# A change to a kernel

A Trainium2 kernel in raw Bass. Each change is traced through the code before it is run; then its result is given, and at the end why.

## The inputs

From the reference program:

~~~python
D_MODEL = 1024
BATCH = 1
SEQ = 512
DEPTH = 2
HEAD_DIM = 64
MLA_HEADS = 6
MLA_NOPE = 64
MLA_ROPE = 32
MLA_V = 64
MLA_Q_LORA = 256
MLA_KV_LORA = 128
NSA_HEADS = 6
NSA_KV_HEADS = 2
NSA_GROUP = NSA_HEADS // NSA_KV_HEADS
NSA_BRANCHES = 3
CMP_LEN = 32
CMP_STRIDE = 16
CMP_HIDDEN = 128
SEL_LEN = 64
SEL_TOPK = 16
WINDOW = 512
SB_HEADS = 4
D_MIX = MLA_HEADS * MLA_V + NSA_HEADS * HEAD_DIM + SB_HEADS * HEAD_DIM
D_FF = 2816
ROPE_THETA = 500000.0
PARTIAL_ROT = HEAD_DIM // 4
Q_BLOCK = 128
EPS = 1e-6
NEG_INF = -1e30
FORCE_SCORE = 1e4
NSA_KV_W = NSA_KV_HEADS * HEAD_DIM
IN_WIDTHS = (MLA_Q_LORA, MLA_KV_LORA, MLA_ROPE,
             NSA_HEADS * HEAD_DIM,
             NSA_KV_W, NSA_KV_W, NSA_KV_W, NSA_KV_W, NSA_KV_W, NSA_KV_W,
             NSA_HEADS * NSA_BRANCHES,
             SB_HEADS * HEAD_DIM, SB_HEADS * HEAD_DIM, SB_HEADS * HEAD_DIM)
D_IN = sum(IN_WIDTHS)
DEPTH_2 = 1
CHUNK = 128
GM_GROUPS = 8
GM_GROUP_DIM = 64
WINDOW_2 = 128
Q_HEADS = 8
def setup_inputs(seed=0):
    out = dict(first_inputs(seed))
    for name, value in second_inputs(seed + 1).items():
        if name != "x":
            out[name + "_2"] = value
    return out
def setup_inputs(seed=0):
    import zlib
    import numpy as np
    out = dict(_drawn_inputs(seed))
    spreads = {}
    factors = {'mla_q_norm': 5.514,
     'mla_kv_norm': 4.479,
     'nsa_gate_bias': 4.326,
     'nsa_cmp_pos_k': 8.0,
     'ffn2_norm': 2.926,
     'attn_norm_g_2': 3.288,
     'gm_v_norm_g_2': 6.896,
     'gm_b_spatial_2': 6.128,
     'attn_sinks_2': 61.112,
     'ffn_norm_g_2': 2.679,
     'router_group_b_2': 3.308,
     'router_expert_b_2': 32.913}
    for name, (base, spread) in spreads.items():
        noise = np.random.default_rng([zlib.crc32(name.encode()), seed]).standard_normal(out[name].shape)
        drawn = base * np.exp(spread * noise) if base else spread * noise
        out[name] = __import__('jax').numpy.asarray(drawn.astype(out[name].dtype))
    for name, factor in factors.items():
        out[name] = (out[name] * factor).astype(out[name].dtype)
    return out
~~~

## The kernel

This version passes the check below. Parts that the changes do not touch are left out, as marked.

~~~python
from contextlib import ExitStack
import numpy as np
import concourse.bass as bass
from concourse import mybir
ALU = mybir.AluOpType
ACT = mybir.ActivationFunctionType
AX = mybir.AxisListType
F32 = mybir.dt.float32
P = 128
S = 512
D = 1024
KC = D // P
TB = S // P
# ... lines 14 to 17 left out
FS = 256
GC = 0.7978845608028654
HD = 64
C_CQ, C_CKV, C_KR, C_NQ, C_KC, C_VC, C_KS, C_VS, C_KW, C_VW, C_G, C_SQ, C_SK, C_SV, C_END = (
    int(v) for v in np.cumsum([0, 256, 128, 32, 384, 128, 128, 128, 128, 128, 128, 18, 256, 256, 256]))
_CONST = {}
_CN = 0
for _name, _n in (("ident", 128), ("ones", 128), ("negones", 128), ("negtri", 128), ("causal", 128),
# ... lines 26 to 32 stand in the diff
    t = np.zeros((P, _CN), np.float32)
    def put(name, a):
        a = np.asarray(a, np.float32)
        t[:a.shape[0], _CONST[name][0]:_CONST[name][0] + a.shape[1]] = a
    r = np.arange(P)
# ... lines 38 to 65 left out
    put("desc4", np.tile(4.0 - np.arange(4), (P, 1)))
    put("desc16", np.tile(16.0 - np.arange(16), (P, 1)))
# ... lines 68 to 73 left out
    nf = np.maximum(dist, 1).astype(np.float32)
    large = 16 + (np.log(nf / np.float32(16)) / np.float32(np.log(8.0)) * np.float32(16)).astype(np.int32)
    bucket = np.where(dist < 16, dist, np.minimum(large, 31))
    rows = np.zeros((32, 384), np.float32)
    for j in range(384):
# ... lines 79 to 84 stand in the diff
    [("cq", 0, 0, "act"), ("cq", 1, 0, "act"), ("ckv", 0, 1, "act"), ("kr", 0, 1, "act")]
    + [("nq", 0, 2, "act"), ("nq", 1, 2, "act"), ("nq", 2, 3, "act"), ("kc", 0, 3, "act")]
    + [("vc", 0, 4, "act"), ("ks", 0, 4, "act"), ("vs", 0, 5, "act"), ("kw", 0, 5, "act")]
# ... lines 88 to 105 left out
NSL = D_FF // FS
# ... lines 107 to 121 left out
UNITS = []
# ... lines 123 to 125 left out
        for _b in br:
            UNITS.append((_kind, _h, _i, _b, _b == br[0], _b == br[-1]))
NU = len(UNITS)
# ... lines 129 to 135 stand in the diff
        up_step(i * 2 + 1, 1)
        down_step(i * 2, 0, False)
        up_step(i * 2 + 2, 0)
# ... lines 139 to 143 left out
def build(nc, a, out):
    with ExitStack() as ctx:
        def sb(name, shape):
            return ctx.enter_context(nc.sbuf_tensor(name, shape, F32))
        def sem(name):
            return ctx.enter_context(nc.semaphore(name))
        const = sb("const", [P, _CN])
        def cst(name, rows=P, lo=0, hi=None):
            c0, c1 = _CONST[name]
            return const[0:rows, c0 + lo:(c1 if hi is None else c0 + hi)]
        ident = cst("ident")
        x_T = sb("x_T", [P, KC, S])
        h_T = sb("h_T", [P, KC, S])
        o_T = sb("o_T", [P, KC, S])
        slot = [sb(f"weights{s}", [P, 2048]) for s in range(3)]
        hid = sb("hid", [P, 4, S])
        et = sb("exp_tile", [P, 2, S])
        rt = sb("recip_tile", [P, S])
        lora = sb("lora", [P, 4, S])
        rstd = sb("rstd", [P, S])
        arena = sb("arena", [P, 18000])
        probs = sb("probs", [P, 3, S])
        probs_T = sb("probs_T", [P, 2, S])
# ... lines 167 to 180 left out
        sinks = sb("sinks", [P, 8])
        rel = sb("rel", [32, 8])
        bs = sb("bs", [8, P])
        rw = sb("rw", [P, KC, 20])
        rb = sb("rb", [P, 20])
# ... lines 186 to 192 stand in the diff
            n = int(np.prod(dims))
            v = arena[:, off[0]:off[0] + n]
# ... lines 195 to 207 left out
        sv = view(TB, 256)
# ... lines 209 to 217 left out
        sig_b = o_T
        bias_t = view(8, 256)
        gv = view(S)
        ab_T = view(8, S)
        assert off[0] <= 18000, off[0]
# ... lines 223 to 229 stand in the diff
        sb_bank = [score[0:3], [score[3], turn[0], turn[1]]]
        sb_a = [lora, probs]
        sb_e = q6
        def sb_cols(t, j, lo, hi):
            b, o = SB_PLACE[j]
# ... lines 235 to 241 stand in the diff
        small_loaded = sem("small_loaded")
        acc_full = sem("acc_full")
        acc_free = [sem(f"acc_free{i}") for i in range(2)]
        x_final = sem("x_final")
        squared = sem("squared")
# ... lines 247 to 250 left out
        gu_full = sem("gu_full")
        sig_ready = sem("sig_ready")
        hid_done = sem("hid_done")
# ... lines 254 to 289 left out
        rel_stored = sem("rel_stored")
        bias_loaded = sem("bias_loaded")
# ... lines 292 to 299 stand in the diff
            return l * per_layer + n
        B1, BM, B2 = 0, T_FF, T_FF + T_MIX
        F1, FM, F2 = 0, T_FF, T_FF + T_MIX - NHD
        TG = 4 * NSL
        def full_at(l, base, n):
            return at(l, TLF, base + n + 1)
        def mix_full(l, n):
            return full_at(l, FM, n if n <= T_LIN else n - NHD)
        def free_at(l, base, n):
            return at(l, TL // 2, base // 2 + n // 2 + 1)
        def gu_at(l, base, n):
            return at(l, TG, base + n + 1)
# ... lines 312 to 324 left out
        x_gate = a["expert_w_gate_2"].rearrange("a e (c p) f -> (a e) p c f", p=P)
        x_up = a["expert_w_up_2"].rearrange("a e (c p) f -> (a e) p c f", p=P)
        x_down = a["expert_w_down_2"].rearrange("a e (c p) f -> (a e) p c f", p=P)
        def s3(s, c, n):
            return slot[s][:, 0:c * n].rearrange("p (c n) -> p c n", n=n)
        SECOND = ([("u", 0), ("u", 256), ("v", 0), ("v", 256), ("q", 0), ("q", 256), ("kv", 0)]
# ... lines 331 to 333 left out
        SEC_DMAS = [4 if n == "q" else 1 for n, _ in SECOND]
        NSEC = len(SECOND)
        SEC_T = ([("u", c, c // 2) for c in range(4)]
# ... lines 337 to 339 left out
                 + [("wst", b, None) for b in range(2)]
                 + [("sv", c, None) for c in range(4)]
                 + [("swa", h, None) for h in range(8)]
# ... lines 343 to 349 stand in the diff
        LAST2 = {ld: j for j, (_, _, ld) in enumerate(SEC_T) if ld is not None}
# ... lines 351 to 357 stand in the diff
            sp.dma_start(const[:, :], a["const"]).then_inc(params_loaded, 16)
            sp.dma_start(x_in, x_tok).then_inc(x_loaded, 16)
            with nc.allow_non_contiguous_dma(reason="small parameter vectors, once"):
                for i, name in enumerate(("ffn1_norm", "mix_norm", "ffn2_norm")):
# ... lines 362 to 375 left out
                sp.dma_start(gbias[:, :, :],
                             a["nsa_gate_bias"].partition_broadcast(P)).then_inc(params_loaded, 16)
                sp.dma_start(sinks[:, :],
                             a["attn_sinks_2"][0].partition_broadcast(P)).then_inc(params_loaded, 16)
                sp.dma_start(rel[:, :], a["rel_bias_2"]).then_inc(params_loaded, 16)
                sp.dma_start(bs[:, :], a["gm_b_spatial_2"][0]).then_inc(params_loaded, 16)
                sp.dma_start(rb[:, 0:4], a["router_group_b_2"][0].partition_broadcast(P)).then_inc(params_loaded, 16)
                sp.dma_start(rb[:, 4:20], a["router_expert_b_2"][0].rearrange("g e -> (g e)")
                             .partition_broadcast(P)).then_inc(params_loaded, 16)
# ... lines 385 to 390 left out
            def ffn(l, ph):
                gub, fb = ph * 2 * NSL, (F1, F2)[ph]
# ... lines 393 to 472 left out
            sp.wait_ge(x_final, KC * 3 * DEPTH)
            sp.dma_start(ws_n, a["gm_w_spatial_2"][0].rearrange("g t s -> t g s")).then_inc(ws_loaded, 16)
            sp.dma_start(gv, a["gm_v_norm_g_2"][0].partition_broadcast(P)).then_inc(ws_loaded, 16)
            for n, (name, c0) in enumerate(SECOND):
                s = n % 3
                if n < 2:
                    sp.wait_ge(gu_full, gu_at(L, 0, 0))
                elif n == 2:
                    sp.wait_ge(acc_full, full_at(L, 0, 0))
                else:
                    sp.wait_ge(acc_full, full_at(L, 0, full2(LAST2[n - 3] + 1)))
                if name == "q":
                    for c in range(2):
                        for g in range(2):
                            h = c0 // 128 + c + 4 * g
                            sp.dma_start(s3(s, KC, 256)[:, :, 128 * c + 64 * g:128 * c + 64 * g + 64],
                                         w_in2[:, :, 1024 + HD * h:1024 + HD * h + HD]).then_inc(w_loaded[s], 16)
                elif name in ("pa", "pb"):
                    sp.dma_start(s3(s, 4, 512), (w_pa if name == "pa" else w_pb)[:, :, c0:c0 + 512]
                                 ).then_inc(w_loaded[s], 16)
                elif name == "wo":
                    sp.dma_start(s3(s, KC, 256), w_out2[:, :, c0:c0 + 256]).then_inc(w_loaded[s], 16)
                else:
                    first = {"u": 0, "v": 512, "kv": 1536, "gate": 1792}[name]
                    sp.dma_start(s3(s, KC, 256), w_in2[:, :, first + c0:first + c0 + 256]
                                 ).then_inc(w_loaded[s], 16)
                if n == 6:
                    sp.wait_ge(relrow_ready, 1)
                    sp.dma_start(rel_dram, rrow.unsqueeze(1).broadcast_to([8, P, 384])).then_inc(rel_stored, 16)
# ... lines 502 to 536 stand in the diff
            sp.wait_ge(y_stored, 16 * TB)
        N_PARAMS = 16 * (1 + 3 * DEPTH + 4 + 2 * DEPTH + 11)
        L = DEPTH
        OUT_HEADS = [("mla", h) for h in range(6)] + [("nsa", h) for h in range(6)]
        ROPES = ([(q6[0:96, h, :], "mla", ("uq", h)) for h in range(6)]
# ... lines 542 to 561 left out
        def taken(eng, l, base, n):
            eng.wait_ge(acc_free[n % 2], free_at(l, base, n + 2))
        def unit_info(n):
            kind, h, i, br, first, last = UNITS[n]
# ... lines 566 to 598 left out
        def _(pe):
            mm = nc.tensor.matmul
            def acc_wait(l, base, n):
                pe.wait_ge(acc_free[n % 2], free_at(l, base, n))
                return acc[n % 2]
            def slot_wait(s, l, n_dmas):
                pe.wait_ge(w_loaded[s], at(l, 16 * SLOT_DMAS[s], 16 * n_dmas))
            def norm(k):
                pe.wait_ge(summed, k + 1)
# ... lines 608 to 614 stand in the diff
                        for w in range(2):
                            if c == 0:
                                slot_wait(w, l, dma_base[w] + sl + 1)
                            for kc in range(KC):
                                if isinstance(sl, int) and sl + c + w == 0:
                                    pe.wait_ge(h_ready, k * KC + kc + 1)
                                m = mm(score[2 * w + c][:, :], s3(w, KC, FS)[:, kc, c * P:(c + 1) * P],
                                       h_T[:, kc, :], start=kc == 0, stop=kc == KC - 1)
                        m.then_inc(gu_full, 1)
                def down(sl, par, last):
                    slot_wait(2, l, dma_base[2] + sl + 1)
                    pe.wait_ge(hid_done, at(l, TG, gub + sl * 2 + 4))
                    for c in range(KC):
                        pe.wait_ge(acc_free[c % 2], at(l, TL // 2, free_base // 2 + sl * (KC // 2) + c // 2 + 1))
                        for j in range(2):
                            m = mm(acc[c % 2][:, :], s3(2, 2, D)[:, j, c * P:(c + 1) * P],
                                   hid[:, 2 * par + j, :], start=j == 0, stop=j == 1)
                        m.then_inc(acc_full, 1)
                run_slices(pe, n, up, down)
# ... lines 634 to 684 left out
            def mix(l):
                for n, (name, i, ld, who) in enumerate(MIX):
# ... lines 687 to 738 left out
                    elif name == "rope":
                        t, kind, _ = ROPES[i]
# ... lines 741 to 751 left out
                    elif name in ("xs_k", "xs_v"):
                        src = nk[:, 0 if name == "xs_k" else 3, :]
                        pick = cst("ident", lo=i * HD, hi=(i + 1) * HD)
# ... lines 755 to 789 left out
                def sb_values(h):
                    r = slice((h % 2) * HD, (h % 2) * HD + HD)
                    ps = acc_wait(l, BM, T_LIN + NHD + h)
# ... lines 793 to 796 left out
                    m.then_inc(acc_full, 1)
# ... lines 798 to 807 left out
                for c in range(KC):
                    ld = W_OUT0 + c // 2
                    slot_wait(ld % 3, l, NSL + sum(MIX_DMAS[ld % 3:ld + 1:3]))
                    ps = acc_wait(l, BM, T_HEAD + c)
                    linear(ps, ld % 3, 256, (c % 2) * P, P, o_T, KC).then_inc(acc_full, 1)
            pe.sem_inc(acc_free[0], 1)
            pe.sem_inc(acc_free[1], 1)
# ... lines 815 to 820 stand in the diff
                if c >= 2:
                    pe.wait_ge(x_final, c - 1)
                for b in range(TB):
                    m = nc.tensor.transpose(turn[c % 2][:, b * P:(b + 1) * P], x_in[:, b, c * P:(c + 1) * P], ident)
                m.then_inc(xt_full, 1)
            pe.wait_ge(x_final, KC)
# ... lines 827 to 838 left out
            for n, (name, i, ld) in enumerate(SEC_T):
                if ld is not None:
                    s = ld % 3
                    slot_wait(s, L, sum(SEC_DMAS[s:ld + 1:3]))
# ... lines 843 to 854 left out
                if (name, i) == ("pa", 0):
                    taken(pe, L, 0, T2["swa", 6])
                    taken(pe, L, 0, T2["swa", 7])
                if (name, i) == ("wo", 0):
                    pe.wait_ge(merged_ready, KC)
# ... lines 860 to 867 stand in the diff
                elif name == "v":
                    m = by_token(ps, s, 256, 0, 256, (2 * (i % 2), 2 * (i % 2) + 1))
                elif name == "k":
                    m = linear(ps, s, 256, 0, P, h_T, KC)
# ... lines 872 to 884 left out
                elif name in ("pa", "pb"):
                    m = linear(ps, s, 512, (i % 4) * P, P, ab_T if name == "pa" else ab_T[:, 4:8, :], 4)
                elif name == "wo":
                    m = linear(ps, s, 256, (i % 2) * P, P, sig_a, KC)
                elif name == "route":
                    for b in range(TB):
# ... lines 891 to 901 stand in the diff
                if n >= 2:
                    pe.wait_ge(y_ready, n - 1)
                for c in range(4):
                    m = nc.tensor.transpose(turn[n % 2][:, c * P:(c + 1) * P],
# ... lines 906 to 908 left out
        def _(act):
            fn = nc.scalar.activation
            def norm(k):
                for c in range(KC):
                    act.wait_ge(x_final, k * KC + c + 1)
                    fn(h_T[:, c, :], x_T[:, c, :], ACT.Square).then_inc(squared, 1)
# ... lines 915 to 917 left out
                fn(rstd[:, :], rstd[:, :], ACT.Exp, scale=-0.5).then_inc(rstd_ready, 1)
            def slices(l, gub, n):
                def up(sl, par):
                    for c in range(2):
                        act.wait_ge(gu_full, gu_at(l, gub, sl * 2 + c + 1))
                        fn(et[:, c, :], score[c][:, :], ACT.Exp, scale=-1.0).then_inc(sig_ready, 1)
                run_slices(act, n, up, lambda *x: None)
            def attend(l, per, u0, n_units, info, fr, fbase, head0, dest, sink):
                def exps(n):
                    u = info(n)
                    w, st = u["w"], n % 4
                    act.wait_ge(max_ready, at(l, per, u0 + n + 1))
                    if n >= 3 and not sink:
                        act.wait_ge(t_full, at(l, per, u0 + n - 2))
# ... lines 932 to 1031 left out
            for n, (name, i, ld) in enumerate(SEC_T):
                if name in ("u", "v", "q", "k", "vtok", "gate"):
                    act.wait_ge(acc_full, full_at(L, 0, full2(n + 1)))
# ... lines 1035 to 1037 left out
                    elif name == "v":
                        b, hf = i % 2, i // 2
# ... lines 1040 to 1049 left out
                    m.then_inc(acc_free[n % 2], 1)
                if name == "gate" and i < 8:
                    act.wait_ge(gelu_pre, 2 * L + i + 1)
                    fn(probs[:, i % 2, :], probs[:, i % 2, :], ACT.Exp, scale=-2 * GC).then_inc(gelu_exp, 1)
                if name == "gate" and i == 10:
                    act.wait_ge(ln_pre, 1)
                    fn(lnst[:, 2, :], lnst[:, 1, :], ACT.Ln, scale=1.0 / 512, bias=eps[:, :])
                    act.drain()
                    fn(lnst[:, 3, :], lnst[:, 2, :], ACT.Exp, scale=-0.5).then_inc(ln_rstd, 1)
                if (name, i) == ("swa", 0):
# ... lines 1060 to 1070 stand in the diff
                fn(y_out[:, n // 2, (n % 2) * S:(n % 2 + 1) * S], turn[n % 2][:, :], ACT.Copy).then_inc(y_ready, 1)
        @block.vector
        def _(dve):
            V = nc.vector
            def norm(k, dest=h_T):
                dve.wait_ge(rstd_ready, k + 1)
                for c in range(KC):
                    V.scalar_tensor_tensor(dest[:, c, :], x_T[:, c, :], gains[:, bass.ds(k, 1), c:c + 1][:, 0, :],
                                           rstd[:, :], ALU.mult, ALU.mult).then_inc(h_ready, 1)
                    if dest is x_T:
                        dve.drain().then_inc(x_final, 1)
                        square_sum(k + 1, c - 1)
            def square_sum(k, c):
                if 1 <= c < KC - 1:
                    dve.wait_ge(squared, k * KC + c + 1)
# ... lines 1086 to 1092 stand in the diff
                        V.tensor_scalar(et[:, c, :], et[:, c, :], 1.0, None, ALU.add)
                        dve.drain()
                        V.reciprocal(rt[:, :], et[:, c, :])
# ... lines 1096 to 1106 stand in the diff
                    for c in range(KC):
                        dve.wait_ge(acc_full, full_at(l, base, sl * KC + c + 1))
                        V.scalar_tensor_tensor(x_T[:, c, :], acc[c % 2][:, :], coef, x_T[:, c, :],
                                               ALU.mult, ALU.add).then_inc(acc_free[c % 2], 1)
                        if last:
                            dve.drain().then_inc(x_final, 1)
                            square_sum(k, c - 1)
                def step(sl, par):
                    up(sl, par, (0,))
                    down(sl - 1, 1 - par, False)
                    up(sl, par, (1,))
                up(0, 0)
                with dve.Fori(0, (n - 1) // 2) as i:
                    step(i * 2 + 1, 1)
                    step(i * 2 + 2, 0)
                if n % 2 == 0:
                    step(n - 1, 1)
                down(n - 1, (n - 1) % 2, True)
            def attend(l, per, u0, n_units, info, sink):
                def maxima(n):
# ... lines 1127 to 1129 left out
                    dve.wait_ge(s_full, at(l, per, u0 + n + 1))
                    if sink:
                        if n >= 3:
                            dve.wait_ge(t_full, at(l, per, u0 + n - 2))
# ... lines 1134 to 1179 left out
            def mix(l):
                for n, (name, i, ld, who) in enumerate(MIX):
# ... lines 1182 to 1202 left out
                    elif name == "rope":
                        t, kind, _ = ROPES[i]
# ... lines 1205 to 1271 left out
            def route(n, ps):
                V.tensor_tensor(lg[:, :, :], ps[:, 0:80].rearrange("p (b g) -> p b g", g=20),
                                rb[:, :].unsqueeze(1).broadcast_to([P, TB, 20]), ALU.add
                                ).then_inc(acc_free[n % 2], 1)
# ... lines 1276 to 1286 left out
                first_max(rx[:, 5, :, :], 2, rx[:, 6, :, :], "desc16", 16, 3, rx[:, 7, :, :])
                V.tensor_scalar(rx[:, 8, :, :], rx[:, 7, :, :], NEG, None, ALU.mult)
                dve.drain()
# ... lines 1290 to 1295 stand in the diff
                V.tensor_reduce(rx[:, 12, :, 6:7], rx[:, 1, :, 0:4], AX.X, ALU.add)
                dve.wait_ge(route_exp, 2)
                V.tensor_scalar(rx[:, 12, :, 7:8], rx[:, 11, :, 0:1], 1.0, None, ALU.add)
# ... lines 1299 to 1308 left out
                V.tensor_tensor(comb[:, :, :], rx[:, 6, :, :], rx[:, 8, :, :], ALU.add).then_inc(comb_done, 1)
            V.memset(eps[:, :], EPS).then_inc(eps_ready, 1)
            dve.wait_ge(params_loaded, N_PARAMS)
            for c in range(KC):
                dve.wait_ge(xt_full, c + 1)
                V.tensor_copy(x_T[:, c, :], turn[c % 2][:, :]).then_inc(x_final, 1)
# ... lines 1315 to 1326 left out
            V.tensor_tensor(rrow, turn[0][0:8, 0:384], cst("window_row", rows=8), ALU.add).then_inc(relrow_ready, 1)
# ... lines 1328 to 1358 left out
            for b in range(TB):
                m = V.scalar_tensor_tensor(vtok[:, b, :], vtok[:, b, :], lnst[:, 3, b:b + 1], gv, ALU.mult, ALU.mult)
# ... lines 1361 to 1367 stand in the diff
                    t = (sig_a if i < 8 else sig_b)[:, i % 8, :]
                    V.tensor_scalar(t, t, 1.0, None, ALU.add)
                    dve.drain()
                    V.reciprocal(t, t)
                elif name == "wst":
                    V.tensor_tensor(ws_T[:, 4 * i:4 * i + 4, :], ps[:, :].rearrange("p (g t) -> p g t", t=P),
                                    cst("tril").unsqueeze(1).broadcast_to([P, 4, P]), ALU.mult
                                    ).then_inc(acc_free[n % 2], 1)
                elif name == "sv":
                    V.tensor_tensor(ab_T[:, i, :], ps[:, :], u_T[:, i, :], ALU.mult).then_inc(acc_free[n % 2], 1)
# ... lines 1378 to 1380 left out
                elif name == "pa":
                    V.tensor_tensor(sig_a[:, i, :], ps[:, :], sig_a[:, i, :], ALU.mult).then_inc(acc_free[n % 2], 1)
                elif name == "pb":
                    dve.drain()
                    V.tensor_tensor(rt[:, :], ps[:, :], sig_b[:, i, :], ALU.mult).then_inc(acc_free[n % 2], 1)
                    dve.drain()
                    V.tensor_tensor(sig_a[:, i, :], sig_a[:, i, :], rt[:, :], ALU.add).then_inc(merged_ready, 1)
                elif name == "wo":
                    V.tensor_tensor(x_T[:, i, :], ps[:, :], x_T[:, i, :], ALU.add).then_inc(acc_free[n % 2], 1)
                    dve.drain().then_inc(x_final, 1)
                    square_sum(3 * L + 2, i - 1)
                    if i == KC - 1:
# ... lines 1393 to 1401 stand in the diff
    from concourse.bass_utils import run_bass_kernel_spmd as run
    nc = bacc.Bacc("TRN2", target_bir_lowering=False, num_devices=1)
# ... lines 1404 to 1413 left out
~~~

## The check

Each version is built for the chip and then run in the instruction-level simulator with its race detector on. The run must end, and the outputs must be finite and agree with the reference within bounds. A version can fail by a data race, a semaphore race, a deadlock, NaN or inf, wrong values, a read of memory that it has not written, or a refusal by the build. The simulator fills memory that was never written with NaN and refuses most reads of bytes that still belong to an earlier tile.

## Change 1, to the kernel above

~~~diff
--- before.py
+++ after.py
@@ -26,7 +26,7 @@
                   ("strict", 128), ("tril", 128), ("r_mla", 96), ("r_nsa", 128), ("cos_mla", 512),
                   ("sin_mla", 512), ("cos_nsa", 512), ("sin_nsa", 512), ("cmp_mask", 4 * 31),
                   ("cmp_valid", 4), ("desc4", 4), ("desc16", 16), ("group_rows", 4 * 128),
-                  ("bucket_rows", 384), ("window_row", 384)):
+                  ("bucket_rows", 384), ("window_row", 384), ("iota", 512), ("slot_number", 4)):
     _CONST[_name] = (_CN, _CN + _n)
     _CN += _n
 def constant_table():
@@ -79,6 +79,8 @@
         if ok[j]:
             rows[bucket[j], j] = 1.0
     put("bucket_rows", rows)
+    put("iota", np.tile(np.arange(S), (P, 1)))
+    put("slot_number", r[:, None] + P * np.arange(S // P)[None, :])
     put("window_row", np.tile(np.where(ok, 0.0, NEG), (8, 1)))
     return t
 MIX = (
@@ -129,7 +131,7 @@
 NSA_HALF = lambda h: (h // 3, h % 3)
 SWA_UNITS = [(h, i) for h in range(8) for i in range(TB)]
 NX = 16
-MOE_SLICES = NX * 2
+XF = 512
 def run_slices(eng, n, up_step, down_step):
     up_step(0, 0)
     with eng.Fori(0, (n - 1) // 2) as i:
@@ -186,7 +188,10 @@
         lg = sb("lg", [P, TB, 20])
         rx = sb("rx", [P, 14, TB, 16])
         comb = sb("comb", [P, TB, 16])
-        comb_T = sb("comb_T", [16, S])
+        member = sb("member", [P, TB, 16])
+        rank = sb("rank", [P, TB, 16])
+        passes = sb("passes", [P, 2])
+        n_passes = ctx.enter_context(nc.sbuf_tensor("n_passes", [P, 1], mybir.dt.int32))
         eps = sb("eps", [P, 1])
         off = [0]
         def view(*dims):
@@ -223,7 +228,18 @@
         ws_T = lora[:, 0:2, :].rearrange("p a (b c) -> p (a b) c", c=P)
         ws_n = lora[:, 2:4, :].rearrange("p a (b c) -> p (a b) c", c=P)
         rrow = rt[0:8, 0:384]
-        cb = probs_T
+        big = [arena[:, k * 4096:(k + 1) * 4096].rearrange("p (c f) -> p c f", f=XF) for k in range(4)]
+        xg_w, xu_w = [big[0], big[2]], [big[1], big[3]]
+        xd = ([t[:, :].rearrange("p (c d) -> p c d", d=D) for t in slot]
+              + [h_T[:, 0:4, :].rearrange("p a b -> p (a b)").rearrange("p (c d) -> p c d", d=D)])
+        xd_w = [xd[0:2], xd[2:4]]
+        h_tok = o_T[:, :, :].rearrange("p a b -> p (a b)").rearrange("p (b d) -> p b d", d=D)
+        mine_T = [h_T[:, 4 + 2 * q:6 + 2 * q, :].rearrange("p a (c t) -> p (a c) t", t=P) for q in range(2)]
+        pick = [lora[:, q, :].rearrange("p (b t) -> p b t", t=P) for q in range(2)]
+        place = [lora[:, 2 + q, :] for q in range(2)]
+        rows = [probs_T[:, :, :], arena[:, 16384:16384 + 2 * S].rearrange("p (a t) -> p a t", t=S)]
+        rows_T = hid[0:16, 2:4, :]
+        xhid, xhid_T, y_slot = hid[:, 0, :], hid[:, 1, :], hid[:, 2:4, :]
         acc = [ctx.enter_context(nc.psum_tensor(f"acc{i}", [P, S], F32)) for i in range(2)]
         score = [ctx.enter_context(nc.psum_tensor(f"score{i}", [P, S], F32)) for i in range(4)]
         turn = [ctx.enter_context(nc.psum_tensor(f"turn{i}", [P, S], F32)) for i in range(2)]
@@ -235,7 +251,7 @@
             return t[:, b, o + lo:o + hi]
         SB_BANKS = ((0, S), (1, S), (2, 2 * P))
         rel_dram = nc.dram_tensor("rel_scratch", [8, P, 384], F32, kind="Internal").ap()
-        comb_dram = nc.dram_tensor("comb_scratch", [16, S], F32, kind="Internal").ap()
+        rows_dram = nc.dram_tensor("rows_scratch", [16, 2, S], F32, kind="Internal").ap()
         params_loaded = sem("params_loaded")
         x_loaded = sem("x_loaded")
         w_loaded = [sem(f"w_loaded{s}") for s in range(3)]
@@ -292,8 +308,29 @@
         merged_ready = sem("merged_ready")
         route_pre = sem("route_pre")
         route_exp = sem("route_exp")
-        comb_stored = sem("comb_stored")
-        cb_loaded = [sem(f"cb_loaded{i}") for i in range(2)]
+        rows_stored = sem("rows_stored")
+        member_ready = sem("member_ready")
+        rank_ready = sem("rank_ready")
+        passes_ready = sem("passes_ready")
+        htok_full = sem("htok_full")
+        htok_ready = sem("htok_ready")
+        xgate_loaded = [sem(f"xgate_loaded{i}") for i in range(2)]
+        xup_loaded = [sem(f"xup_loaded{i}") for i in range(2)]
+        xdown_loaded = [sem(f"xdown_loaded{i}") for i in range(2)]
+        rows_loaded = [sem(f"rows_loaded{i}") for i in range(2)]
+        pick_ready = sem("pick_ready")
+        gathered = sem("gathered")
+        mine_ready = sem("mine_ready")
+        xgu_full = sem("xgu_full")
+        xsig_ready = sem("xsig_ready")
+        xhid_ready = sem("xhid_ready")
+        xhid_turned = sem("xhid_turned")
+        xhidt_ready = sem("xhidt_ready")
+        xdown_full = sem("xdown_full")
+        yslot_ready = sem("yslot_ready")
+        place_ready = sem("place_ready")
+        scattered = sem("scattered")
+        scatter_taken = sem("scatter_taken")
         y_ready = sem("y_ready")
         y_stored = sem("y_stored")
         def at(l, per_layer, n):
@@ -343,7 +380,7 @@
                  + [("pa", c, 15 + c // 4) for c in range(8)]
                  + [("pb", c, 17 + c // 4) for c in range(8)]
                  + [("wo", c, 19 + c // 2) for c in range(8)]
-                 + [("route", 0, None), ("combt", 0, None)])
+                 + [("route", 0, None), ("rank", 0, None), ("combt", 0, None), ("rankt", 0, None)])
         NT2 = len(SEC_T)
         assert NT2 % 2 == 0 and NSEC % 3 == 2
         T2 = {(n, i): j for j, (n, i, _) in enumerate(SEC_T)}
@@ -351,7 +388,6 @@
         SWA0 = T2["swa", 0]
         def full2(n):
             return n - max(0, min(n - SWA0, 8))
-        BMOE, FMOE = NT2, NT2 - 8
         block = ctx.enter_context(nc.Block())
         @block.sync
         def _(sp):
@@ -502,35 +538,41 @@
                     sp.wait_ge(rel_stored, 16)
                     sp.dma_start(bias_t, bass.AP(rel_dram.tensor, 127, [[383, P], [384 * P, 8], [1, 256]])
                                  ).then_inc(bias_loaded, 16)
-            sp.wait_ge(acc_free[T2["combt", 0] % 2], free_at(L, 0, T2["combt", 0] + 2))
-            sp.dma_start(comb_dram, comb_T[:, :]).then_inc(comb_stored, 16)
-            sp.wait_ge(comb_stored, 16)
-            def x_ups(e, half, sl):
-                par = half
-                for s, w in ((0, x_gate), (1, x_up)):
-                    if not isinstance(sl, int) or sl > 0:
-                        sp.wait_ge(gu_full, gu_at(L, 0, sl * 2))
-                    else:
-                        sp.wait_ge(acc_full, full_at(L, 0, full2(LAST2[NSEC - 2 + s] + 1)))
-                    sp.dma_start(s3(s, KC, FS), w[e][:, :, half * FS:(half + 1) * FS]).then_inc(w_loaded[s], 16)
-                if not isinstance(sl, int) or sl > 1:
-                    sp.wait_ge(hid_done, L * TG + 2 + sl * 2 - 2)
-                sp.dma_start(cb[:, par, :], comb_dram[bass.ds(e, 1), :][0].partition_broadcast(P)).then_inc(cb_loaded[par], 16)
-            def x_downs(e, half, sl):
-                if not isinstance(sl, int) or sl > 0:
-                    sp.wait_ge(acc_full, full_at(L, FMOE, sl * KC))
-                else:
-                    sp.wait_ge(acc_full, full_at(L, 0, full2(LAST2[NSEC - 3] + 1)))
-                sp.dma_start(s3(2, 2, D), x_down[e][:, 2 * half:2 * half + 2, :]).then_inc(w_loaded[2], 16)
-            x_ups(0, 0, 0)
-            x_ups(0, 1, 1)
-            x_downs(0, 0, 0)
-            with sp.Fori(0, NX - 1) as i:
-                x_ups(i + 1, 0, i * 2 + 2)
-                x_downs(i, 1, i * 2 + 1)
-                x_ups(i + 1, 1, i * 2 + 3)
-                x_downs(i + 1, 0, i * 2 + 2)
-            x_downs(NX - 1, 1, MOE_SLICES - 1)
+            sp.wait_ge(acc_full, full_at(L, 0, full2(T2["wo", KC - 1] + 1)))
+            def x_weights(e, n, q):
+                sp.wait_ge(xgu_full, n + 1)
+                sp.dma_start(xg_w[q], x_gate[e]).then_inc(xgate_loaded[q], 16)
+                sp.dma_start(xu_w[q], x_up[e]).then_inc(xup_loaded[q], 16)
+            def x_rest(e, n, q):
+                sp.wait_ge(xdown_full, n + 1)
+                for t in range(2):
+                    sp.dma_start(xd_w[q][t], x_down[e][:, 2 * t:2 * t + 2, :]).then_inc(xdown_loaded[q], 16)
+                sp.wait_ge(place_ready, n + 1)
+                sp.dma_start(rows[q],
+                             rows_dram[bass.ds(e, 1)][0].partition_broadcast(P)).then_inc(rows_loaded[q], 16)
+            x_weights(0, 0, 0)
+            for q in range(2):
+                n = T2["combt" if q == 0 else "rankt", 0]
+                sp.wait_ge(acc_free[n % 2], free_at(L, 0, n + 2))
+            sp.dma_start(rows_dram, rows_T).then_inc(rows_stored, 16)
+            sp.wait_ge(rows_stored, 16)
+            sp.wait_ge(htok_ready, 2 * TB)
+            sp.wait_ge(passes_ready, 1)
+            n_p = sp.value_load(n_passes[0:1, 0:1], min_val=1, max_val=TB)
+            x_rest(0, 0, 0)
+            x_weights(1, 1, 1)
+            x_rest(1, 1, 1)
+            with sp.Fori(2, NX // 2 + 1) as i:
+                for q in range(2):
+                    x_weights(i * 2 + (q - 2), i * 2 + (q - 2), q)
+                    x_rest(i * 2 + (q - 2), i * 2 + (q - 2), q)
+            with sp.If(n_p > 1):
+                with sp.Fori(1, n_p) as ps_:
+                    with sp.Fori(1, NX // 2 + 1) as i:
+                        n = sp.snap(ps_ * NX + i * 2)
+                        for q in range(2):
+                            x_weights(i * 2 + (q - 2), n + (q - 2), q)
+                            x_rest(i * 2 + (q - 2), n + (q - 2), q)
             for b in range(TB):
                 sp.wait_ge(y_ready, 2 * b + 2)
                 sp.dma_start(y_tok[:, b, :], y_out[:, b, :]).then_inc(y_stored, 16)
@@ -608,7 +650,7 @@
                 mm(turn[0][:, :], cst("ones"), h_T[:, 0, :], start=True, stop=False)
                 pe.wait_ge(squared, k * KC + KC)
                 mm(turn[0][:, :], cst("ones"), h_T[:, KC - 1, :], start=False, stop=True).then_inc(ssq_full, 1)
-            def slices(l, base, free_base, gub, dma_base, n, k, per=1):
+            def slices(l, base, free_base, gub, dma_base, n, k):
                 def up(sl, par):
                     for c in range(2):
                         pe.wait_ge(hid_done, at(l, TG, gub + sl * 2 + c + 1))
@@ -815,6 +857,11 @@
             pe.sem_inc(acc_full, 1)
             pe.sem_inc(gu_full, 1)
             pe.sem_inc(hid_done, 2)
+            pe.sem_inc(mine_ready, 1)
+            pe.sem_inc(xgu_full, 2)
+            pe.sem_inc(xdown_full, 2)
+            pe.sem_inc(place_ready, 2)
+            pe.sem_inc(scatter_taken, 2)
             pe.wait_ge(params_loaded, N_PARAMS)
             pe.wait_ge(x_loaded, 16)
             for c in range(KC):
@@ -860,8 +907,20 @@
                 if name == "route":
                     norm(3 * L + 2)
                     pe.wait_ge(h_ready, KC * (3 * L + 3))
+                if name == "rank":
+                    for j in range(2 * TB):
+                        b, hf = j // 2, j % 2
+                        if j >= 2:
+                            pe.wait_ge(htok_ready, j - 1)
+                        for c in range(4):
+                            m = nc.tensor.transpose(turn[j % 2][:, c * P:(c + 1) * P],
+                                                    h_T[:, 4 * hf + c, b * P:(b + 1) * P], ident)
+                        m.then_inc(htok_full, 1)
+                    pe.wait_ge(member_ready, 1)
                 if name == "combt":
                     pe.wait_ge(comb_done, 1)
+                if name == "rankt":
+                    pe.wait_ge(rank_ready, 1)
                 ps = acc_wait(L, 0, n)
                 if name in ("u", "q", "gate"):
                     m = linear(ps, s, 256, (i % 2) * P, P, h_T, KC, KC * (3 * L + 1) if n == 0 else None)
@@ -891,11 +950,76 @@
                         for kc in range(KC):
                             m = mm(ps[:, b * 20:(b + 1) * 20], h_T[:, kc, b * P:(b + 1) * P], rw[:, kc, :],
                                    start=kc == 0, stop=kc == KC - 1)
-                elif name == "combt":
+                elif name == "rank":
                     for b in range(TB):
-                        m = nc.tensor.transpose(ps[0:16, b * P:(b + 1) * P], comb[:, b, :], ident)
+                        for j in range(b + 1):
+                            mm(ps[:, b * 16:(b + 1) * 16], cst("strict" if j == b else "ones"), member[:, j, :],
+                               start=j == 0, stop=j == b)
+                    for b in range(TB):
+                        m = mm(ps[:, 64:80], cst("ones"), member[:, b, :], start=b == 0, stop=b == TB - 1)
+                elif name in ("combt", "rankt"):
+                    for b in range(TB):
+                        m = nc.tensor.transpose(ps[0:16, b * P:(b + 1) * P],
+                                                (comb if name == "combt" else rank)[:, b, :], ident)
                 m.then_inc(acc_full, 1)
-            slices(L, FMOE, BMOE, 0, [sum(SEC_DMAS[s::3]) for s in range(3)], MOE_SLICES, 3 * L + 2)
+            def gather(pair, q):
+                pe.wait_ge(pick_ready, pair * 2 + q + 1)
+                pe.wait_ge(mine_ready, pair * 2 + q + 1)
+                for c in range(KC):
+                    for b in range(TB):
+                        m = mm(turn[c // 4][:, (c % 4) * P:(c % 4 + 1) * P], h_tok[:, b, c * P:(c + 1) * P],
+                               pick[q][:, b, :], start=b == 0, stop=b == TB - 1)
+                m.then_inc(gathered, 1)
+            def gate_up(pair, q):
+                pe.wait_ge(mine_ready, pair * 2 + q + 2)
+                for w, (wt, sem_) in enumerate(((xg_w, xgate_loaded), (xu_w, xup_loaded))):
+                    pe.wait_ge(sem_[q], pair * 16 + 16)
+                    for c in range(KC):
+                        m = mm(score[w][:, :], mine_T[q][:, c, :], wt[q][:, c, :], start=c == 0, stop=c == KC - 1)
+                m.then_inc(xgu_full, 1)
+            def turn_hidden(pair, q):
+                pe.wait_ge(xhid_ready, pair * 2 + q + 1)
+                for c in range(4):
+                    m = nc.tensor.transpose(score[0][:, c * P:(c + 1) * P], xhid[:, c * P:(c + 1) * P], ident)
+                m.then_inc(xhid_turned, 1)
+            def down_x(pair, q):
+                pe.wait_ge(xhidt_ready, pair * 2 + q + 1)
+                pe.wait_ge(xdown_loaded[q], pair * 32 + 32)
+                for hf in range(2):
+                    for c in range(4):
+                        m = mm(score[2 + hf][:, :], xhid_T[:, c * P:(c + 1) * P],
+                               xd_w[q][c // 2][:, c % 2, hf * S:(hf + 1) * S], start=c == 0, stop=c == 3)
+                m.then_inc(xdown_full, 1)
+            def scatter(pair, q):
+                pe.wait_ge(yslot_ready, pair * 2 + q + 1)
+                pe.wait_ge(place_ready, pair * 2 + q + 3)
+                for c in range(KC):
+                    pe.wait_ge(scatter_taken, pair * 16 + 8 * q + c + 1)
+                    mm(acc[c % 2][:, :], y_slot[:, c // 4, (c % 4) * P:(c % 4 + 1) * P], place[q],
+                       start=True, stop=True).then_inc(scattered, 1)
+            def step(pair, q, first=False, last=False):
+                gate_up(pair, q)
+                if not last:
+                    gather(pair + q, 1 - q)
+                turn_hidden(pair, q)
+                if not first:
+                    scatter(pair - 1 + q, 1 - q)
+                down_x(pair, q)
+            acc_wait(L, 0, NT2)
+            acc_wait(L, 0, NT2 + 1)
+            pe.wait_ge(htok_ready, 2 * TB)
+            pe.wait_ge(passes_ready, 1)
+            n_p = pe.value_load(n_passes[0:1, 0:1], min_val=1, max_val=TB)
+            with pe.Fori(0, n_p) as ps_:
+                pair0 = pe.snap(ps_ * (NX // 2))
+                gather(pair0, 0)
+                step(pair0, 0, first=True)
+                with pe.Fori(0, NX // 2 - 1) as i:
+                    pair = pe.snap(pair0 + i)
+                    step(pair, 1)
+                    step(pair + 1, 0)
+                step(pair0 + (NX // 2 - 1), 1, last=True)
+                scatter(pair0 + (NX // 2 - 1), 1)
             norm(3 * L + 3)
             pe.wait_ge(h_ready, KC * (3 * L + 4))
             for n in range(2 * TB):
@@ -1060,11 +1184,41 @@
                     attend(L, NU, 0, NSW, swa_info, L, 0, SWA0, ab_T[:, 4:8, :], True)
                 if name == "route":
                     norm(3 * L + 2)
+                    for j in range(2 * TB):
+                        act.wait_ge(htok_full, j + 1)
+                        fn(h_tok[:, j // 2, (j % 2) * S:(j % 2 + 1) * S], turn[j % 2][:, :], ACT.Copy
+                           ).then_inc(htok_ready, 1)
                     act.wait_ge(route_pre, 1)
                     fn(rx[:, 1, :, 0:4], rx[:, 0, :, 0:4], ACT.Exp).then_inc(route_exp, 1)
                     act.wait_ge(route_pre, 2)
                     fn(rx[:, 11, :, 0:1], rx[:, 10, :, 0:1], ACT.Exp).then_inc(route_exp, 1)
-            slices(L, 0, MOE_SLICES)
+            def mine_out(pair, q):
+                act.wait_ge(gathered, pair * 2 + q + 1)
+                for t in range(2):
+                    m = fn(mine_T[q][:, 4 * t:4 * t + 4, :], turn[t][:, :].rearrange("p (c t) -> p c t", t=P), ACT.Copy)
+                m.then_inc(mine_ready, 1)
+            def step(pair, q, last=False):
+                act.wait_ge(xgu_full, pair * 2 + q + 3)
+                fn(et[:, 0, :], score[0][:, :], ACT.Exp, scale=-1.0).then_inc(xsig_ready, 1)
+                if not last:
+                    mine_out(pair + q, 1 - q)
+                act.wait_ge(xhid_turned, pair * 2 + q + 1)
+                fn(xhid_T, score[0][:, :], ACT.Copy).then_inc(xhidt_ready, 1)
+                act.wait_ge(xdown_full, pair * 2 + q + 3)
+                for t in range(2):
+                    m = fn(y_slot[:, t, :], score[2 + t][:, :], ACT.Copy)
+                m.then_inc(yslot_ready, 1)
+            act.wait_ge(passes_ready, 1)
+            n_p = act.value_load(n_passes[0:1, 0:1], min_val=1, max_val=TB)
+            with act.Fori(0, n_p) as ps_:
+                pair0 = act.snap(ps_ * (NX // 2))
+                mine_out(pair0, 0)
+                step(pair0, 0)
+                with act.Fori(0, NX // 2 - 1) as i:
+                    pair = act.snap(pair0 + i)
+                    step(pair, 1)
+                    step(pair + 1, 0)
+                step(pair0 + (NX // 2 - 1), 1, last=True)
             norm(3 * L + 3)
             for n in range(2 * TB):
                 act.wait_ge(yt_full, n + 1)
@@ -1086,7 +1240,7 @@
                     m = V.tensor_tensor(h_T[:, 0, :], h_T[:, 0, :], h_T[:, c, :], ALU.add)
                     if c == KC - 2:
                         m.then_inc(summed, 1)
-            def slices(l, base, gub, n, coef, k, experts=False):
+            def slices(l, base, gub, n, coef, k):
                 def up(sl, par, chunks=(0, 1)):
                     for c in chunks:
                         dve.wait_ge(sig_ready, at(l, TG, gub + sl * 2 + c + 1))
@@ -1096,11 +1250,6 @@
                         dve.drain()
                         V.tensor_tensor(rt[:, :], rt[:, :], score[c][:, :], ALU.mult)
                         dve.drain()
-                        if experts:
-                            if c == 0:
-                                dve.wait_ge(cb_loaded[par], sl * 8 + (16 - 8 * par))
-                            V.tensor_tensor(rt[:, :], rt[:, :], cb[:, par, :], ALU.mult)
-                            dve.drain()
                         V.tensor_tensor(hid[:, 2 * par + c, :], rt[:, :], score[2 + c][:, :], ALU.mult
                                         ).then_inc(hid_done, 1)
                 def down(sl, par, last):
@@ -1290,6 +1439,7 @@
                 V.tensor_tensor(rx[:, 8, :, :], rx[:, 8, :, :], rx[:, 5, :, :], ALU.add)
                 dve.drain()
                 first_max(rx[:, 8, :, :], 4, rx[:, 6, :, :], "desc16", 16, 5, rx[:, 9, :, :])
+                V.tensor_tensor(member[:, :, :], rx[:, 7, :, :], rx[:, 9, :, :], ALU.add).then_inc(member_ready, 1)
                 V.tensor_tensor(rx[:, 10, :, 0:1], rx[:, 12, :, 4:5], rx[:, 12, :, 2:3], ALU.subtract
                                 ).then_inc(route_pre, 1)
                 dve.wait_ge(route_exp, 1)
@@ -1361,7 +1511,7 @@
             m.then_inc(vn_ready, 1)
             for n, (name, i, ld) in enumerate(SEC_T):
                 ps = acc[n % 2]
-                if name in ("wst", "sv", "pa", "pb", "wo", "route", "combt"):
+                if name in ("wst", "sv", "pa", "pb", "wo", "route", "rank", "combt", "rankt"):
                     dve.wait_ge(acc_full, full_at(L, 0, full2(n + 1)))
                 if name == "gate":
                     taken(dve, L, 0, n)
@@ -1393,9 +1543,63 @@
                         norm(3 * L + 2)
                 elif name == "route":
                     route(n, ps)
-                elif name == "combt":
-                    V.tensor_copy(comb_T[:, :], ps[0:16, :]).then_inc(acc_free[n % 2], 1)
-            slices(L, FMOE, 0, MOE_SLICES, 1.0, 3 * L + 3, experts=True)
+                elif name == "rank":
+                    V.tensor_scalar(rank[:, :, :], member[:, :, :], -4.0 * S, 4.0 * S, ALU.mult, ALU.add)
+                    V.tensor_reduce(passes[:, 0:1], ps[:, 64:80], AX.X, ALU.max)
+                    dve.drain()
+                    V.tensor_tensor(rank[:, :, :], rank[:, :, :], ps[:, 0:64].rearrange("p (b e) -> p b e", e=16),
+                                    ALU.add).then_inc(acc_free[n % 2], 1)
+                    dve.drain().then_inc(rank_ready, 1)
+                    V.tensor_scalar(passes[:, 1:2], passes[:, 0:1], float(P), 1.0, ALU.is_gt, ALU.add)
+                    for j in range(2, TB):
+                        dve.drain()
+                        V.scalar_tensor_tensor(passes[:, 1:2], passes[:, 0:1], float(j * P), passes[:, 1:2],
+                                               ALU.is_gt, ALU.add)
+                    dve.drain()
+                    V.tensor_copy(n_passes[:, :], passes[:, 1:2]).then_inc(passes_ready, 1)
+                elif name in ("combt", "rankt"):
+                    V.tensor_copy(rows_T[:, 0 if name == "combt" else 1, :], ps[0:16, :]).then_inc(acc_free[n % 2], 1)
+            def choose(e, p_, q):
+                V.tensor_tensor(pick[q], cst("iota").rearrange("p (a t) -> p a t", t=P)[:, bass.ds(p_, 1), :]
+                                .broadcast_to([P, TB, P]),
+                                rank[:, :, bass.ds(e, 1)].broadcast_to([P, TB, P]), ALU.is_equal
+                                ).then_inc(pick_ready, 1)
+            def take(pair, q):
+                for c in range(KC):
+                    dve.wait_ge(scattered, pair * 16 + 8 * q + c + 1)
+                    V.tensor_tensor(x_T[:, c, :], acc[c % 2][:, :], x_T[:, c, :], ALU.add
+                                    ).then_inc(scatter_taken, 1)
+            def step(pair, q, e, p_, first=False, last=False):
+                if not last:
+                    choose(e + 1, p_, 1 - q)
+                dve.wait_ge(xsig_ready, pair * 2 + q + 1)
+                V.tensor_scalar(et[:, 0, :], et[:, 0, :], 1.0, None, ALU.add)
+                dve.drain()
+                V.reciprocal(rt[:, :], et[:, 0, :])
+                dve.drain()
+                V.tensor_tensor(rt[:, :], rt[:, :], score[0][:, :], ALU.mult)
+                dve.drain()
+                V.tensor_tensor(xhid, rt[:, :], score[1][:, :], ALU.mult).then_inc(xhid_ready, 1)
+                dve.wait_ge(rows_loaded[q], pair * 16 + 16)
+                V.scalar_tensor_tensor(place[q], rows[q][:, 1, :], cst("slot_number")[:, bass.ds(p_, 1)],
+                                       rows[q][:, 0, :], ALU.is_equal, ALU.mult).then_inc(place_ready, 1)
+                if not first:
+                    take(pair - 1 + q, 1 - q)
+            dve.drain()
+            n_p = dve.value_load(n_passes[0:1, 0:1], min_val=1, max_val=TB)
+            with dve.Fori(0, n_p) as ps_:
+                pair0 = dve.snap(ps_ * (NX // 2))
+                choose(0, ps_, 0)
+                step(pair0, 0, 0, ps_, first=True)
+                with dve.Fori(0, NX // 2 - 1) as i:
+                    pair = dve.snap(pair0 + i)
+                    step(pair, 1, i * 2 + 1, ps_)
+                    step(pair + 1, 0, i * 2 + 2, ps_)
+                step(pair0 + (NX // 2 - 1), 1, NX - 1, ps_, last=True)
+                take(pair0 + (NX // 2 - 1), 1)
+            dve.drain().then_inc(x_final, KC)
+            for c in range(KC):
+                square_sum(3 * L + 3, c)
             norm(3 * L + 3)
 def kernel(**inputs):
     import concourse.bacc as bacc
~~~

### Trace

1. Hunks in order.
 - Constants: `iota` (512 columns) and `slot_number` (4).
 - `MOE_SLICES` goes; `XF = 512` comes.
 - `comb_T` goes; `member`, `rank`, `passes`, int32 `n_passes` come.
 - Aliases: `big[0..3]` on arena 0..16384; `xd` on the three slots and `h_T[:, 0:4]`; `h_tok` on `o_T`; `mine_T` on `h_T` 4..7; `pick` and `place` on `lora`; `rows` on `probs_T` and arena 16384..17408; `rows_T`, `xhid`, `xhid_T`, `y_slot` on `hid`.
 - `rows_dram` [16, 2, S], new semaphores, `SEC_T` gains `rank` and `rankt`, `BMOE`/`FMOE` go.
 - SP streams whole experts in passes. PE gains presets, transposes, rank matmuls and the expert loop; ACT and DVE match. DVE `slices` loses `experts`.

2. Space and shapes. Per partition: +2064 for constants, +512 for `member` and `rank`, +12 for the pass counters, -2048 for `comb_T`: about 540 bytes more. The total cannot be formed, because lines 167 to 180 are left out. `rows[1]` ends at column 17408, below 18000. `mine_T` takes 1024 columns as 8 x 128. A gate block is 8 x 512 = 4096 columns, exactly one `big`.

3. Routing order. Does ACT, waiting on `htok_full` before `route_pre`, block DVE's `route_exp`? PE issues the eight groups of transposes before `pe.wait_ge(member_ready, 1)`, and ACT frees `turn` by `htok_ready`. ACT then reaches `route_pre`. No cycle forms. `member` reads `rx` 7 and 9 right after `first_max`; the earlier call is followed at once by a read of `rx` 7, and DVE would need an ordering there, so the helper's unseen end matters equally to that line. The drains after `member` come before the rank branch reads it.

4. Rank. `NT2` grows by 2 and stays even, so route, rank, combt, rankt take acc 0, 1, 0, 1. Each matmul group closes before the next `start`, so clearing the bank's bits loses nothing, as the Trainium skill's PSUM page describes (`first_mm` clears bits, not data). Members get 0 + earlier count, the others 2048 or more, above `iota`'s 511. The rows of `strict` are left out; either 0/1 triangle gives distinct ranks 0..count-1. The reduce is drained before the add whose completion frees acc[1]. `n_passes` is 1 plus one for each of 128, 256, 384 exceeded, with drains between the dependent steps.

5. First loads. `x_weights(0, 0, 0)` overwrites arena 0..8192 after all `wo` matmuls; those waited for `merged_ready`, so `sig_a`, `ab_T` and earlier views are finished. `rows_T` is copied under `acc_free` of combt and rankt, both awaited before the store, and `rows_stored` before any load. `h_T[:, 0:4]` is overwritten by `x_rest(1, 1, 1)` only after `htok_ready` 8, hence after route matmuls and transposes.

6. SP counts, with n = 2*pair + q. Presets of 2 let n = 0 and 1 through. At n = 2, `xgu_full >= 3` means expert 0's gate/up is done; `xdown_full >= 3` and `place_ready >= 3` release its down weights and rows. `Fori(2, 9)` covers experts 2..15; a later pass's `Fori(1, 9)` covers 0..15 with n = 16*ps onward. One load per q and pair gives `pair * 16 + 16`; two down DMAs give +32, awaited in full. The next load on a semaphore is issued only after the previous count was consumed, so the DMA page's hazard of two streams sharing one count does not arise.

7. PE against ACT. `gather(n)` wants `mine_ready >= n+1`: preset 1 plus n copies, so `turn` is free. `gate_up(n)` wants n+2, so its own copy is finished. Can `gate_up(n)` overwrite `score[0]` under a reader? `down_x(n-1)` before it waited `xhidt_ready`, and `turn_hidden(n-1)` waited `xhid_ready`, which follows DVE's reads of `score[0]` and `score[1]`. `down_x(n)` follows `scatter(n-1)`, which waited for the `y_slot` copies out of `score[2:4]`. ACT rewrites `y_slot` after `xdown_full`, behind `scatter(n-1)` in PE's in-order matmuls. `y_slot` against the `rows_T` store: ACT's first write needs down weights that SP issued after `rows_stored`.

8. DVE buffers. `choose(n)` rewrites `pick[q]` read by `gather(n-2)`: in step n-2 DVE waited `xsig_ready`, downstream of that gather. `place(n)` rewrites the buffer of `scatter(n-2)`, all of whose chunks `take(n-2)` awaited in step n-1. At a pass boundary `take(15)` has run before n = 16. `xhid(n)` follows `gate_up(n)`, behind `turn_hidden(n-1)`.

9. Accumulator chain. `scatter(n)` chunk c waits for 8n+c+1; preset 2 means take index 8n+c-2 is done, the last user of that bank. Does `take(15)` read `x_T` stale just after `take(14)`, with no drain? Chunk 0 of scatter 15 needs 121, thus take index 118 (expert 14, chunk 6) complete; chunk 7 needs index 125. Each old chunk write is complete before the wait on `scattered` passes.

10. Deadlock over one middle step, n = 5. PE: gate_up 5, gather 6, turn 5, scatter 4, down 5. DVE: choose 6, hidden 5, place 5, take 4. Place 5 needs rows 5, which SP issues after down 3 and place 3. ACT: exp 5, copy 6, turned 5, y 5. Every wait points backwards. First (no scatter, no take) and last (no gather, no choose, no copy) match on all three engines.

11. Values and operands. Empty slots give zero columns, so zero hidden rows and finite output. `place` is (rank == slot) times comb, with row 0 = comb and row 1 = rank as stored. Scatter puts d on partitions, tokens along columns, matching `x_T`. Each DVE instruction reads at most one PSUM tensor; the SBUF inputs start at partition 0. DMA never addresses PSUM.

12. Tail. `dve.drain().then_inc(x_final, KC)` adds the eight that the old down added singly, after the takes. An increment of 8 on a drain is unusual; the Trainium skill does not show a builder refusing it. `square_sum` runs the same inner indices, and ACT's squares over `h_T` follow the last scatter, hence the last down.

13. Weighing. No printed line shows a missing order or wrong count. The riskiest new access is `take(15)` on `x_T` straight after `take(14)`, closed by `pe.wait_ge(scatter_taken, pair * 16 + 8 * q + c + 1)`. What remains is builder acceptance of run-time loop bounds and the unseen space total. The version is expected to pass.

Verdict before the run: it passes the check (chance of passing: 82 in 100).

### Result

The version failed with a data race.

~~~text
RaceCondition: Single-core race (core 0)
READ(h_T) without proper synchronization with prior op WRITE(h_T) which is DVE instruction #2412, but this READ is only synchronized with DVE instructions through #2411.
Prior Instruction I-9775 : DVE TensorTensor wait:S[squared]>=74 out=[dt.float32@h_T_set:[[4096, 128], [1, 512]]] in=[dt.float32@h_T_set:[[4096, 128], [1, 512]], dt.float32@h_T_set+512:[[4096, 128], [1, 512]]] op=AluOpType.add 
Current Instruction I-9777 : DVE TensorTensor wait:S[squared]>=75 out=[dt.float32@h_T_set:[[4096, 128], [1, 512]]] in=[dt.float32@h_T_set:[[4096, 128], [1, 512]], dt.float32@h_T_set+1024:[[4096, 128], [1, 512]]] op=AluOpType.add 
~~~

## Trying a fix

The message names two DVE additions on `h_T` chunk 0: the prior one waits for `squared` 74 and adds the chunk at +512; the current one waits for 75 and adds that at +1024. With k = 3 * 2 + 3 = 9, these are `square_sum` calls c = 1 and c = 2. Each reads the running sum that the previous call wrote, and `square_sum` has no drain inside. Every older caller drains between calls. The change made one drain add `KC`, then looped over bare calls, and the ACT count in `squared` does not order DVE's own write. A drain is needed between successive additions. Placing it in the new loop mends all of them there and leaves the already drained callers alone; no other printed caller lacks one.

~~~diff
--- before.py
+++ after.py
@@ -1600,4 +1600,5 @@
             dve.drain().then_inc(x_final, KC)
             for c in range(KC):
+                dve.drain()
                 square_sum(3 * L + 3, c)
             norm(3 * L + 3)
~~~

Each addition for c = 2 to 6 now starts after the previous write to `h_T[:, 0, :]` is complete. The drains carry no increments, so `x_final`, `squared` and `summed` keep their counts, and no wait is added on another engine. No memory is taken. The reported pair lies after the expert loop, so little remains but the last norm and the output. The remaining risk is wrong values from the expert passes or an unseen fault in the tail. Chance of passing: 88 in 100.

The patched version passed the check.

The run confirms that the drain in the new loop cures the fault, with every hunk of the change kept; the patched version was not run on a chip. The drains at c = 0, 1 and 7 separate no two additions of the running sum. A drain inside `square_sum` before its add would also serve, as would a wait on a semaphore that the previous addition itself increments, so a drain is not the only order possible. "Each reads the running sum that the previous call wrote" holds for c = 2 to 6; the call for c = 1 reads ScalarE's square of chunk 0, since the call for c = 0 adds nothing. "Every older caller drains between calls" reaches past the print, since lines 1315 to 1326 are left out; it holds of the three printed callers.

## Why change 1 failed

The rule that decides is that program order alone does not make a same-engine read-after-write safe, as the Trainium skill's VectorE page says. Before the change, the drain in front of each call, in the old last `down`, protected these additions. That page measured stale per-partition scalars and tile tails, not a whole 512-column operand at the same offset, so harm on a chip is unclear.

The trace in hindsight. Step 12 went wrong. It said "`square_sum` runs the same inner indices, and ACT's squares over `h_T` follow the last scatter". The indices are indeed the same, 1 to 6, but the spacing is not. The step assumed without checking that successive calls were still ordered, and spent its doubt on an increment of 8 on a drain.

The printed code was enough. The old `down` prints the drain and `square_sum(k, c - 1)` together inside its loop, while the new drain stands once, before the loop. The body of `square_sum` is printed partly in the kernel and partly in the diff's context.

Step 13's "No printed line shows a missing order or wrong count" falls with it. Step 9 did ask the same-engine question for `x_T`, where the wait on `scatter_taken` closes it; the loop a few lines later was not asked. The byte sum of 540 in step 2 recounts correctly.

To carry over. When a change merges several `drain().then_inc(...)` calls into one increment, list every same-engine accumulation that each old drain separated, and check that each read of the accumulator still follows a drain or a wait that shows the previous write complete; a wait on another engine's semaphore supplies it only where that engine had waited for the write, itself or through another engine, as TensorE does through `scatter_taken` in step 9 and ScalarE does not for `squared`.
